# A change to a kernel

A Trainium2 kernel in Tile. Each change is traced through the code before it is run; then its result is given, and at the end why.

## The inputs

From the reference program:

~~~python
D_MODEL = 1024
BATCH = 1
SEQ = 1024
DEPTH = 1
GRID_W = 64
CTX_LEN = 256
N_FOURIER_GROUPS = 4
FOURIER_GROUP_DIM = 128
FOURIER_WIDTH = N_FOURIER_GROUPS * FOURIER_GROUP_DIM
DN_HEADS = 8
DN_HEAD_DIM = 128
DN_WIDTH = DN_HEADS * DN_HEAD_DIM
DN_CONV = 3
DN_CHUNK = 64
N_DIR = 2
N_BRANCH = 2
D_FF = 2816
FFN_CONV = 3
NORM_EPS = 1e-6
L2_EPS = 1e-6
OFF_F = 0
OFF_Q = OFF_F + FOURIER_WIDTH
OFF_K = OFF_Q + DN_WIDTH
OFF_V = OFF_K + DN_WIDTH
OFF_Z = OFF_V + DN_WIDTH
OFF_B = OFF_Z + DN_WIDTH
OFF_A = OFF_B + N_DIR * DN_HEADS
OFF_G = OFF_A + N_DIR * DN_HEADS
IN_WIDTH = OFF_G + N_BRANCH * D_MODEL
kernel_name = "hybrid_fourier_deltanet_convffn_dit"
_drawn_inputs = setup_inputs
def setup_inputs(seed: int = 0) -> dict:
    key = jax.random.key(seed)
    ks = jax.random.split(key, 24)
    nrm = lambda k, shape, scale: jax.random.normal(k, shape, jnp.float32) * scale
    gain = lambda k, n: 1.0 + nrm(k, (DEPTH, n), 0.02)
    x = nrm(ks[0], (BATCH, SEQ, D_MODEL), 1.0)
    c = nrm(ks[1], (BATCH, D_MODEL), 1.0)
    ctx = nrm(ks[2], (BATCH, CTX_LEN, D_MODEL), 1.0)
    c_ctx = nrm(ks[3], (D_MODEL,), 1.0)
    w_ada = nrm(ks[4], (DEPTH, D_MODEL, 6 * D_MODEL), 0.5 * D_MODEL ** -0.5)
    b_ada = nrm(ks[5], (DEPTH, 6 * D_MODEL), 0.01)
    norm_pre_mix = gain(ks[6], D_MODEL)
    norm_post_mix = gain(ks[7], D_MODEL)
    norm_pre_ffn = gain(ks[8], D_MODEL)
    norm_post_ffn = gain(ks[9], D_MODEL)
    w_in = nrm(ks[10], (DEPTH, D_MODEL, IN_WIDTH), D_MODEL ** -0.5)
    conv_qkv = nrm(ks[11], (DEPTH, DN_CONV, 3 * DN_WIDTH), DN_CONV ** -0.5)
    a_log = jnp.log(jax.random.uniform(ks[12], (DEPTH, N_DIR, DN_HEADS), jnp.float32, 1.0, 16.0))
    dt = jnp.exp(jax.random.uniform(ks[13], (DEPTH, N_DIR, DN_HEADS), jnp.float32,
                                    math.log(1e-3), math.log(1e-1)))
    dt_bias = dt + jnp.log(-jnp.expm1(-dt))
    dn_norm = gain(ks[14], DN_HEAD_DIM)
    w_fourier = nrm(ks[15], (DEPTH, FOURIER_WIDTH, D_MODEL), FOURIER_WIDTH ** -0.5)
    w_dn = nrm(ks[16], (DEPTH, DN_WIDTH, D_MODEL), DN_WIDTH ** -0.5)
    w_out = nrm(ks[17], (DEPTH, D_MODEL, D_MODEL), D_MODEL ** -0.5)
    w_up = nrm(ks[18], (DEPTH, D_MODEL, 2 * D_FF), D_MODEL ** -0.5)
    conv_ffn = nrm(ks[19], (DEPTH, FFN_CONV, FFN_CONV, D_FF), 1.0 / FFN_CONV)
    w_down = nrm(ks[20], (DEPTH, D_FF, D_MODEL), D_FF ** -0.5)
    return {"x": x, "c": c, "ctx": ctx, "c_ctx": c_ctx, "w_ada": w_ada, "b_ada": b_ada,
            "norm_pre_mix": norm_pre_mix, "norm_post_mix": norm_post_mix,
            "norm_pre_ffn": norm_pre_ffn, "norm_post_ffn": norm_post_ffn,
            "w_in": w_in, "conv_qkv": conv_qkv, "a_log": a_log, "dt_bias": dt_bias,
            "dn_norm": dn_norm, "w_fourier": w_fourier, "w_dn": w_dn, "w_out": w_out,
            "w_up": w_up, "conv_ffn": conv_ffn, "w_down": w_down}
def setup_inputs(seed=0):
    import zlib
    import numpy as np
    out = dict(_drawn_inputs(seed))
    spreads = {}
    factors = {'ctx': 7.279,
     'c_ctx': 8.0,
     'b_ada': 3.65,
     'norm_pre_mix': 6.765,
     'norm_post_mix': 8.0,
     'norm_pre_ffn': 23.582,
     'norm_post_ffn': 32.267,
     'dn_norm': 8.0}
    for name, (base, spread) in spreads.items():
        noise = np.random.default_rng([zlib.crc32(name.encode()), seed]).standard_normal(out[name].shape)
        drawn = base * np.exp(spread * noise) if base else spread * noise
        out[name] = __import__('jax').numpy.asarray(drawn.astype(out[name].dtype))
    for name, factor in factors.items():
        out[name] = (out[name] * factor).astype(out[name].dtype)
    return out
~~~

## The kernel

This version passes the check below. Parts that the changes do not touch are left out, as marked.

~~~python
import heapq
import math
import numpy as np
import concourse.bass as bass
import concourse.tile as tile
from concourse import mybir
F32 = mybir.dt.float32
F32R = mybir.dt.float32r
AF = mybir.ActivationFunctionType
ALU = mybir.AluOpType
PSUM = bass.MemoryType.PSUM
DRAM = bass.MemoryType.DRAM
P = 128
T = 1024
TC = 256
D = 1024
KT = D // P
NH = 8
NF = 4
DFF = 2816
NC_FF = DFF // P
EPS = 1e-6
# ... lines 23 to 28 stand in the diff
    out, cur = [], None
    for tok in side.replace("(", " ( ").replace(")", " ) ").split():
        if tok == "(":
            cur = []
        elif tok == ")":
            out.append(cur)
            cur = None
        elif cur is None:
            out.append([tok])
        else:
            cur.append(tok)
    return out
def _rearranged(arr, pattern, sizes):
    lhs, rhs = (_groups(p_) for p_ in pattern.split("->"))
    dims, names = [], []
    for g, n in zip(lhs, arr.shape):
        known = math.prod(sizes[x] for x in g if x in sizes)
        for x in g:
            dims.append(sizes[x] if x in sizes else n // known if len(g) > 1 else n)
            names.append(x)
    arr = arr.reshape(dims).transpose([names.index(x) for g in rhs for x in g])
    flat, i = [], 0
    for g in rhs:
        flat.append(math.prod(arr.shape[i:i + len(g)]))
# ... lines 53 to 83 stand in the diff
        self.slot, self.arr, self.dtype, self.chain, self.region = slot, arr, dtype, chain, region
    @property
    def shape(self):
        return self.arr.shape
# ... lines 88 to 94 stand in the diff
        new, shared = _rearranged(self.arr, pattern, sizes)
        return self._next(new, ("rearrange", (pattern,), sizes), None if shared else self.arr)
    def broadcast_to(self, shape):
        return self._next(np.broadcast_to(self.arr, shape), ("broadcast_to", (list(shape),), {}))
    def bitcast(self, dtype):
        return self._next(self.arr, ("bitcast", (dtype,), {}), dtype=dtype)
    def resolve(self):
        ap = self.slot.get()
        for name, args, kw in self.chain:
# ... lines 104 to 122 stand in the diff
        self.prog, self.name, self.real = prog, name, real
# ... lines 124 to 130 stand in the diff
    try:
        return np.shares_memory(a, b, max_work=2000)
    except Exception:
        return True
class Program:
    LAT = {("PE", "DVE"): 200, ("PE", "ACT"): 200, ("DVE", "PE"): 256, ("ACT", "PE"): 281}
    def __init__(self, tc):
# ... lines 138 to 150 stand in the diff
        n = math.prod(shape[1:])
        ins = [x for x in list(args[1:]) + list(kw.values()) if isinstance(x, View)]
        psum = any(v.slot.space == PSUM for v in ins)
        if eng == "PE":
            if method == "transpose":
                return args[1].shape[0] * 2 / 2.4
            rhs = args[2]
            n = max(math.prod(rhs.shape[1:]), math.prod(args[1].shape[1:]))
            return n * (1 if rhs.dtype == F32R and n >= 256 else 4) / 2.4 + 2
        if eng == "DVE":
            if method == "reciprocal":
                return 65 + 6.3 * n
            ptr = any(v.shape[-1] == 1 and v.arr.size <= P for v in ins) and method in ("tensor_scalar", "scalar_tensor_tensor")
            fast = method in ("tensor_copy", "tensor_scalar") and not psum and out.slot.space != PSUM
            return 66 + n / (1.92 if fast else 0.96) + (61 if ptr else 0)
        if eng == "ACT":
            aps = any(isinstance(kw.get(x), View) for x in ("scale", "bias", "accum_out"))
            return (51 if psum else 93) + n * 0.833 + (93 if aps else 0)
        if eng == "POOL":
            if method == "memset":
                return 36 + 0.83 * n
            if kw.get("op") == ALU.pow:
                return 300 + 165 * n
            if method == "tensor_copy":
                return 119 + 3.33 * n
            if method == "affine_select":
                return 1060
            return 140 + 2.12 * n
        run = 1
        view = out if isinstance(out, View) else args[1]
        if isinstance(view, View):
            a_ = view.arr
            for d in range(a_.ndim - 1, -1, -1):
                if a_.shape[d] > 1 and a_.strides[d] != run:
                    break
                run *= a_.shape[d]
# ... lines 187 to 255 stand in the diff
        todo, order = [o for o in nodes if not left[o]], []
        while todo:
            o = todo.pop()
            order.append(o)
            for q in o.succs:
                left[q] -= 1
                if not left[q]:
                    todo.append(q)
# ... lines 264 to 293 stand in the diff
                if can[n]:
                    t = free[n]
                elif wait[n]:
                    t = max(free[n], wait[n][0][0])
                else:
                    continue
                if best is None or t < best[0]:
                    best = (t, n)
            t, n = best
            while wait[n] and wait[n][0][0] <= t + AHEAD:
                _, c, o = heapq.heappop(wait[n])
                heapq.heappush(can[n], (-o.rank, c, o))
            o = heapq.heappop(can[n])[2]
            t = max(t, o.ready)
            o.start = t
# ... lines 309 to 340 stand in the diff
        if o.eng == q.eng and o.eng != "SP":
            return 0.0 if o.eng == "PE" else 127.0
# ... lines 343 to 367 stand in the diff
    wst = pool("wst", bufs=3)
    def cload(name, shape=None, src=None):
        src = a[name] if src is None else src
        t = const.tile(list(shape or src.shape), F32, name=f"c_{name}")
        sp.dma_start(t, src)
        return t
    def ps(tag, shape, name):
        return psum.tile(shape, F32, tag=tag, name=name, bufs=2 if tag == "pp" else 1)
    rota = [["pp"], 0]
    def bank(shape, name):
        rota[1] += 1
        return ps(rota[0][rota[1] % len(rota[0])], shape, name)
    cc = cload("cc")
    ident = cload("ident", src=a["cst"][:, 0:128])
# ... lines 382 to 387 left out
    ve.tensor_scalar(convw, convw, 0.5, None, op0=ALU.mult)
    def split_half(src, h, l, name, eng=None):
        w = wst.tile([P, HALF], F32, tag="w", name=f"w_{name}", bufs=2)
        sp.dma_start(w, src)
        split(h, l, w, se, eng)
    def weights(src, name, eng=None):
        parts = []
        for o in range(0, src.shape[-1], HALF):
            h = wst.tile([P, HALF], F32R, tag="h", name=f"h_{name}{o}")
            l = wst.tile([P, HALF], F32R, tag="l", name=f"l_{name}{o}")
            split_half(src[:, o:o + HALF], h, l, f"{name}{o}", eng)
            parts.append((h, l))
# ... lines 400 to 404 left out
    def product(pt, wl, rhs, nk=KT):
# ... lines 406 to 418 left out
        (eng_l or ve).tensor_tensor(l, src, h.bitcast(F32), op=ALU.subtract)
# ... lines 420 to 422 left out
    dp = pool("delta", bufs=1, side="right")
    bufs = {"qT": 2, "kT": 3, "F": 2, "LT": 4, "th": 2,
            "N": 4, "qh": 2, "S": 4, "R": 2, "vt": 3}
    dp.sizes = {None: T, "th": HALF, "CL": HALF, "K1": HALF, "K2": HALF, "BT": HALF, "tmp": 256,
                "S": P, "R": P, "vt": P}
    def dt(tag, name, shape=(P, T), dtype=F32):
        return dp.tile(list(shape), dtype, tag=tag, name=name, bufs=bufs.get(tag, 1))
    s = const.tile([P, KT, 2], F32, name="silu_c")
    th = dt("vt", "tanh_c", (P, KT, 2))
    se.activation(th, cc, AF.Tanh, scale=0.5)
    ve.tensor_scalar(s, cc, 0.5, None, op0=ALU.mult)
    ve.scalar_tensor_tensor(s, th, 1.0, s, op0=ALU.add, op1=ALU.mult)
    def rms(xt, name, junk):
        ss = const.tile([P, 1], F32, tag="ss", name=f"ss_{name}", bufs=4)
        se.activation(junk, xt, AF.Square, accum_out=ss)
        ve.tensor_scalar(ss, ss, 1.0 / D, EPS, op0=ALU.mult, op1=ALU.add)
        po.tensor_tensor(ss, ss, mhalf[:, 0:1], op=ALU.pow)
        return ss
    def normed(src, name, tags):
        xs = []
        for i, tag in enumerate(tags):
            xt = dt(tag, f"{name}{i}")
            sp.dma_start(xt, src[i * P:(i + 1) * P, :])
            ss = rms(xt, f"{name}{i}", dt("kn", f"junk_{name}{i}"))
            ve.tensor_scalar(xt, xt, ss, None, op0=ALU.mult)
            xs.append(xt)
        return xs
    def transposed(xn, k, name, tag):
        pt = ps(tag, [P, HALF], f"tr_{name}{k}")
        for i, x_ in enumerate(xn):
            te.transpose(pt[:, i * P:(i + 1) * P], x_[:, k * P:(k + 1) * P], ident)
        return pt
    XY = ("X0", "X1", "Y0", "Y1")
    hcp = pool("hc", bufs=1, side="right")
    hcH = [hcp.tile([P, 4, TC], F32R, name=f"hcH{i}") for i in range(2)]
    hcL = [hcp.tile([P, 4, TC], F32R, name=f"hcL{i}") for i in range(2)]
    xc = [dt(("vn", "GR")[i], f"xc{i}", (P, 4, TC)) for i in range(2)]
    cs = normed(a["ctx"], "ctx", ["LT", "LT"])
    for k in range(KT):
        ve.tensor_copy(xc[k // 4][:, k % 4, :], transposed(cs, k, "c", XY[k % 4])[:, 0:TC])
    mod = const.tile([P, 16, 2], F32, name="mod")
    bada = const.tile([P, 16], F32, name="bada")
    sp.dma_start(bada, a["bada"])
    pm_ = ps("pm", [P, 16, 2], "modp")
    for k in range(KT):
        for half in range(2):
            w = dt("N", f"wada{k}_{half}")
            sp.dma_start(w, a["w_ada"][k * P:(k + 1) * P, half * 1024:(half + 1) * 1024])
            for j in range(8):
                te.matmul(pm_[:, half * 8 + j, :], w[:, j * P:(j + 1) * P], s[:, k, :],
                          start=k + half + j == 0, stop=k == KT - 1 and half * 8 + j == 15)
# ... lines 474 to 480 stand in the diff
        split(hcH[k // 4][:, k % 4, :], hcL[k // 4][:, k % 4, :], xt)
    def hidden_x():
        for g in range(2):
            hs = slice(g * HALF, (g + 1) * HALF)
            xs = normed(a["x"][hs, :], f"x{g}", (["LT"] * 4, ["F", "F", "qh", "qh"])[g])
            for k in range(KT):
                pt = transposed(xs, k, f"x{g}", XY[k % 4])
                xt = dt("th", f"xm{k}{g}", (P, HALF))
                se.activation(xt, pt, AF.Identity, scale=mod[:, 8 + k, 0:1], bias=mod[:, k, 0:1])
                split(hH[k][:, hs], hL[k][:, hs], xt, ve, (ve, po)[k % 2])
# ... lines 491 to 499 left out
    def decays():
        ba = dt("CL", "ba", (P, NCH, 32))
        wba = weights(a["wi"][0], "ba")
        rows = dt("qT", "barows", (32, T))
        rowc = dt("K2", "barowc", (32, TC))
        pt = ps("pp", [P, HALF], "ba_c")
        product(pt[:, 0:TC], wba, hc)
        ve.tensor_copy(rowc, pt[0:32, 0:TC])
        for g in range(2):
            pt = ps("pp", [P, HALF], f"ba_x{g}")
            product(pt, wba, hxh(g))
            ve.tensor_copy(rows[:, g * HALF:(g + 1) * HALF], pt[0:32, :])
        bat = ps("pd", [P, NCH, 32], "bat")
        for c in range(NCH):
            src = rows[:, c * P:(c + 1) * P] if c < 8 else rowc[:, (c - 8) * P:(c - 7) * P]
# ... lines 515 to 527 left out
        ve.tensor_scalar(e_, e_, 1.0, None, op0=ALU.add)
# ... lines 529 to 534 left out
        ve.scalar_tensor_tensor(y, y, 0.0, e_, op0=ALU.max, op1=ALU.add)
        ve.scalar_tensor_tensor(gl_, y, -1.0, alog.rearrange("p (o i) -> p o i", o=1).broadcast_to([P, NCH, 16]),
                                op0=ALU.mult, op1=ALU.mult)
        gps = ps("pd", [P, 4, 80], "gps")
# ... lines 539 to 556 left out
        gtp = ps("pd", [80, 2, P], "gtp")
# ... lines 558 to 595 left out
        ve.tensor_scalar(rk, squares(src, name, ("pd", "pd")), EPS, None, op0=ALU.add)
# ... lines 597 to 600 left out
        ve.tensor_scalar(qn, squares(src, name, ("pd", "pd")), P * EPS, P * EPS * EPS, op0=ALU.mult, op1=ALU.add)
# ... lines 602 to 607 left out
        ve.tensor_tensor(bk, cols(beta), rkb, op=ALU.mult)
        ve.tensor_tensor(b2, bk, rkb, op=ALU.mult)
# ... lines 610 to 631 left out
            pt = ps("pd", [P, 4, P], f"kk_{name}{g}")
# ... lines 633 to 648 left out
                pt = ps("pd", [P, 4, P], f"qkp_{name}{g}")
# ... lines 650 to 681 left out
    def merge_blocks(name, LTs, bk, k2):
# ... lines 683 to 686 left out
        for t_ in (nf, nb):
# ... lines 688 to 693 left out
        pa = ps("pm", [P, NU, 32], f"pa_{name}")
        for u in range(NU):
            for q in range(2):
                lo, hi = bnd[2 * q], bnd[2 * q + 1]
# ... lines 698 to 707 left out
        pb = ps("pm", [P, NU, 32], f"pb_{name}")
        for u in range(NU):
            for q in range(2):
                lo, hi = bnd[2 * q], bnd[2 * q + 1]
                te.matmul(pb[lo, u, :], f1[lo, u, :], am[lo, u, :], start=True, stop=True)
                te.matmul(pb[hi, u, :], b2_[hi, u, :], am[hi, u, :], start=True, stop=True)
        for q in range(2):
            lo, hi = bnd[2 * q], bnd[2 * q + 1]
            se.activation(nf[lo, :, hi], pb[lo], AF.Copy)
            ve.tensor_copy(nb[hi, :, lo], pb[hi])
        pc = ps("pm", [P, NU, 32], f"pc_{name}")
# ... lines 719 to 723 left out
        pd_ = ps("pm", [P, NU, 64], f"pdd_{name}")
# ... lines 725 to 729 left out
        pe_ = ps("pm", [P, NU, 64], f"pee_{name}")
# ... lines 731 to 751 left out
            pt = ps("pp", [P, HALF], f"pc{which}_{h}")
# ... lines 753 to 766 left out
    def step(name, d, S, kT, kn, vn, N, c1, egl_, etl_, qh=None, QKT=None, oo=None, add=False, last=False):
# ... lines 768 to 797 left out
    def prepare_ctx(p, kT, rk, qT, qn):
        made = {}
# ... lines 800 to 814 left out
    def scan_ctx(p, kT, rk, qT, qn, vT, co, cols, fl, N):
        kn, vn = tokens(kT, vT, f"c{p}")
        c1, eglc, etlc = co[3], cols(egl), cols(etl)
        for hh in range(4):
            S = [None, None]
# ... lines 820 to 867 left out
    def scan_head(h, kT, rk, qT, qn, vT, co, cols, fl, N):
# ... lines 869 to 877 left out
        S = []
        for d in range(2):
            s0 = dt_s(f"S0_{h}{d}")
# ... lines 881 to 896 left out
        pt = ps("Y1", [8, P], f"rst{h}")
# ... lines 898 to 903 left out
    def side(kind, n):
# ... lines 905 to 907 left out
        def keep(g, hs, pt):
# ... lines 909 to 911 left out
            t_ = dt("th", f"{kind}h{n}{g}", (P, HALF))
# ... lines 913 to 915 left out
            else:
                se.activation(t_, pt, AF.Tanh, scale=0.5)
                sp.dma_start(gd[int(kind[1]), n, :, hs], t_)
        proj_rows(wl, hxh, f"{kind}_{n}", keep)
    stages = [(f"c{p}", kq_ctx, v_ctx, prepare_ctx, scan_ctx, p) for p in range(2)]
    stages += [(f"x{h}", kq_head, v_head, prepare_head, scan_head, h) for h in range(NH)]
    made, vals, prep, blocks, merged = {}, {}, {}, {}, {}
# ... lines 923 to 928 left out
    def project_kq(i):
        made[i] = stages[i][1](stages[i][5])
# ... lines 931 to 934 left out
    def ready_up(i):
        prep[i] = stages[i][3](stages[i][5], *made[i])
# ... lines 937 to 940 left out
    def merge(i):
        co, _, fl = prep[i]
        merged[i] = merge_blocks(stages[i][0], fl[1], co[2], blocks.pop(i))
    rest = [("z", h) for h in range(NH)] + [(f"g{e}", k) for k in range(KT) for e in (1, 0)]
    def sides(n):
        for _ in range(min(n, len(rest))):
            side(*rest.pop(0))
    project_kq(0)
    hidden_x()
    decays()
# ... lines 951 to 962 stand in the diff
    for i, (name, _, _, _, scan, n) in enumerate(stages):
        ready_up(i + 1)
        co, cols, fl = prep.pop(i)
        scan(n, *made.pop(i), vals.pop(i), co, cols, fl, merged.pop(i))
# ... lines 967 to 972 left out
        if i >= 8:
            side("f", 2 * i - 16)
            side("f", 2 * i - 15)
    ffd = dram.tile([NF, P, T], F32, name="ffd")
    cosn = [dt("F", f"cos{i}", (P, 2, HALF)) for i in range(2)]
# ... lines 978 to 989 left out
    for g4 in range(NF):
# ... lines 991 to 994 left out
        rev = ft[:, T - 1:HALF:-1]
# ... lines 996 to 1000 left out
        for e in range(2):
            pt = ps(("pd", "pm")[e], [P, 4, P], f"dft{g4}{e}")
            for i in range(4):
                te.matmul(pt[:, i, :], fold[:, e, i * P:(i + 1) * P], (cd, sd)[e], start=True, stop=True)
            se.activation(gh[:, e], pt, AF.Copy)
        pt = ps("pd", [1, P], f"mid{g4}")
        te.matmul(pt, ft[:, HALF:HALF + 1], cd, start=True, stop=True)
        mid = dt("R", f"mid{g4}", (1, P))
        ve.tensor_copy(mid, pt)
        pb_ = ps("pd", [P, HALF], f"dfb{g4}")
        for i in range(4):
            te.matmul(pb_, gh[:, 1, i, :], sinn[i // 2][:, i % 2, :], start=i == 0, stop=i == 3)
        bs = dt("K1", f"bs{g4}", (P, HALF))
        se.activation(bs, pb_, AF.Copy)
        pa_ = ps("pm", [P, HALF], f"dfa{g4}")
        for i in range(4):
            te.matmul(pa_, gh[:, 0, i, :], cosn[i // 2][:, i % 2, :], start=i == 0, stop=False)
        te.matmul(pa_, mid, alt, start=False, stop=True)
        fo = dt("GR", f"fo{g4}")
        ve.tensor_tensor(fo[:, 0:HALF], pa_, bs, op=ALU.subtract)
        ve.tensor_tensor(fo[:, T - 1:HALF:-1], pa_[:, 1:HALF], bs[:, 1:HALF], op=ALU.add)
        sp.dma_start(ffd[g4, :, 0:HALF], fo[:, 0:HALF])
        sp.dma_start(ffd[g4, :, HALF + 1:T], fo[:, HALF + 1:T])
# ... lines 1024 to 1031 stand in the diff
    mp = pool("mH", bufs=17, side="right")
    def m_tile(p_, name, dtype=F32R):
        return p_.tile([P, HALF], dtype, tag="m", name=name)
    def half_rows(tiles):
        return lambda g: (lambda k: (tiles[k][0][:, g * HALF:(g + 1) * HALF], tiles[k][1][:, g * HALF:(g + 1) * HALF]))
    ozp = pool("oz", bufs=1, side="right")
    oz = [(ozp.tile([P, T], F32R, name=f"ozH{h}"), ozp.tile([P, T], F32R, name=f"ozL{h}")) for h in range(NH)]
    zt = pool("zt", bufs=2, side="right")
    dn = const.tile([P, 1], F32, name="dnw")
    sp.dma_start(dn, a["dn"])
    def gated(h, g):
        hs = slice(g * HALF, (g + 1) * HALF)
        rb, ot, hz, tz = (zt.tile([P, HALF], F32, tag=t_, name=f"{t_}{h}{g}") for t_ in ("rb", "ot", "hz", "tz"))
# ... lines 1045 to 1047 left out
        ve.tensor_tensor(ot, ot, rb, op=ALU.mult)
        se.activation(tz, hz, AF.Tanh)
        ve.scalar_tensor_tensor(hz, tz, 1.0, hz, op0=ALU.add, op1=ALU.mult)
        ve.scalar_tensor_tensor(hz, hz, dn, ot, op0=ALU.mult, op1=ALU.mult)
        split(oz[h][0][:, hs], oz[h][1][:, hs], hz, se, po)
    def gate_product(kind, n):
        e = int(kind[1])
        wl = weights(a["wi"][(37, 45)[e] + n], f"g{e}_{n}")
        def keepg(g, hs, pt):
            t_ = zt.tile([P, HALF], F32, tag="gs", name=f"gs{e}{n}{g}")
            se.activation(t_, pt, AF.Tanh, scale=0.5)
            sp.dma_start(gd[e, n, :, hs], t_)
        proj_rows(wl, hxh, f"g{e}_{n}", keepg)
    for h in range(NH):
        for _ in range(-(-len(rest) // (NH - h))):
            gate_product(*rest.pop(0))
# ... lines 1064 to 1072 left out
        for lo, hi in ((0, HALF), (HALF + 1, T)):
# ... lines 1074 to 1093 left out
            pt = ps("pd", [1, HALF], f"ada2_{i}{g}")
# ... lines 1095 to 1102 left out
                pq = ps("pd", [P, 4], f"ada2t_{i}{g}")
# ... lines 1104 to 1112 left out
    for k in range(KT):
        wl = weights(a["wd"][k], f"d{k}")
        def used(g, hs, pt):
# ... lines 1116 to 1128 left out
    for k in range(KT):
        wl = weights(a["wf"][k], f"wf{k}")
        def usef(g, hs, pt):
            t_ = gt.tile([P, HALF], F32, tag="t", name=f"tf{k}{g}")
# ... lines 1133 to 1141 left out
        h_, l_ = wop.tile([P, D], F32R, name=f"woH{k}"), wop.tile([P, D], F32R, name=f"woL{k}")
        fill(h_, l_, a["wo"][k * P:(k + 1) * P, :], f"wo{k}")
        wo.append((h_, l_))
    close(gt)
    close(fp)
    x1d = dram.tile([T, D], F32, name="x1d")
    wp = pool("wp", bufs=2, side="right")
    g1r = wp.tile([P, D], F32, name="g1r", bufs=1)
    sp.dma_start(g1r, grow[0:1, :].broadcast_to([P, D]))
    h2H, h2L = [[None] * 2 for _ in range(KT)], [[None] * 2 for _ in range(KT)]
    def post(y2, res, grow_, name, pl, tags=("jk", "pt"), nb=2):
        sq = const.tile([P, 2], F32, tag="sq", name=f"sq_{name}", bufs=4)
        for g in range(2):
            se.activation(pl.tile([P, HALF], F32, tag=tags[0], name=f"jk_{name}{g}", bufs=nb), y2[g], AF.Square,
                          accum_out=sq[:, g:g + 1])
        ve.tensor_tensor(sq[:, 0:1], sq[:, 0:1], sq[:, 1:2], op=ALU.add)
        ve.tensor_scalar(sq[:, 0:1], sq[:, 0:1], 1.0 / D, EPS, op0=ALU.mult, op1=ALU.add)
        po.tensor_tensor(sq[:, 1:2], sq[:, 0:1], mhalf[:, 0:1], op=ALU.pow)
        for g in range(2):
            hs = slice(g * HALF, (g + 1) * HALF)
            t_ = pl.tile([P, HALF], F32, tag=tags[1], name=f"pt_{name}{g}", bufs=nb)
            ve.scalar_tensor_tensor(t_, y2[g], sq[:, 1:2], grow_[:, hs], op0=ALU.mult, op1=ALU.mult)
            ve.tensor_tensor(res[:, hs], res[:, hs], t_, op=ALU.add)
    xn = []
    for t in range(8):
        xt = wp.tile([P, D], F32, tag="xt", name=f"xr{t}", bufs=6)
        sp.dma_start(xt, a["x"][t * P:(t + 1) * P, :])
        pts = [bank([P, HALF], f"wo{t}{g}") for g in range(2)]
        n = 0
        for k in range(KT):
            ts_ = slice((t % 4) * P, (t % 4 + 1) * P)
            for m_, w_ in ((mH[k][t // 4], wo[k][0]), (mH[k][t // 4], wo[k][1]), (mL[k][t // 4], wo[k][0])):
                for g in range(2):
                    te.matmul(pts[g], m_[:, ts_], w_[:, g * HALF:(g + 1) * HALF], start=n == 0, stop=n == 23)
# ... lines 1176 to 1183 stand in the diff
        if t % 4 == 3:
            g = t // 4
            def dst(k):
                h2H[k][g] = m_tile(mp, f"h2H{k}{g}")
                h2L[k][g] = m_tile(lp, f"h2L{k}{g}")
                return h2H[k][g], h2L[k][g]
            for k in range(KT):
                pt = transposed(xn[-4:], k, f"h2{g}", ("pd", "pm")[k % 2])
                hh = wp.tile([P, HALF], F32, tag="hh", name=f"hh{k}{g}")
                se.activation(hh, pt, AF.Identity, scale=mod2[:, 8 + k:9 + k], bias=mod2[:, k:k + 1])
# ... lines 1194 to 1201 stand in the diff
    fpl = pool("ffn", bufs=2, side="right")
    cf = fpl.tile([P, NC_FF, 9], F32, name="cf", bufs=1)
    sp.dma_start(cf, a["cf"])
    ve.tensor_scalar(cf, cf, 0.5, None, op0=ALU.mult)
    apad = [fpl.tile([P, GR + 2, GW + 2], F32, name=f"apad{i}", bufs=1) for i in range(2)]
    for t_ in apad:
        po.memset(t_, 0.0)
    def h2(g):
        return lambda k: (h2H[k][g], h2L[k][g])
    def up_a(c):
# ... lines 1212 to 1216 left out
        acc = fpl.tile([P, GR, GW], F32, tag="acc", name=f"acc{c}")
# ... lines 1218 to 1224 left out
        th_ = fpl.tile([P, T], F32, tag="th", name=f"th{c}", bufs=1)
        se.activation(th_, acc, AF.Tanh)
        ve.scalar_tensor_tensor(acc, th_, 1.0, acc, op0=ALU.add, op1=ALU.mult)
        return acc
    def up_u(c, acc):
        wl = weights(a["wu"][NC_FF + c], f"uu{c}")
        gH = fpl.tile([P, T], F32R, tag="gH", name=f"gH{c}", bufs=4)
        gL = fpl.tile([P, T], F32R, tag="gL", name=f"gL{c}", bufs=4)
# ... lines 1233 to 1238 left out
    def down(first, gs, i0):
        ws = []
        for i in range(len(gs)):
            h_, l_ = dwp.tile([P, D], F32R, tag="h", name=f"wdH{i0 + i}"), dwp.tile([P, D], F32R, tag="l", name=f"wdL{i0 + i}")
            fill(h_, l_, a["wn"][(i0 + i) * P:(i0 + i + 1) * P, :], f"wn{i0 + i}")
            ws.append((h_, l_))
        for t in range(8):
            pts = [ps(f"{'XY'[g]}{t % 2}", [P, HALF], f"dn{i0}_{t}{g}") for g in range(2)]
            n, last = 0, 3 * len(gs) - 1
            ts_ = slice(t * P, (t + 1) * P)
            for i in range(len(gs)):
                for m_, w_ in ((gs[i][0], ws[i][0]), (gs[i][0], ws[i][1]), (gs[i][1], ws[i][0])):
                    for g in range(2):
                        te.matmul(pts[g], m_[:, ts_], w_[:, g * HALF:(g + 1) * HALF], start=n == 0, stop=n == last)
                    n += 1
            for g in range(2):
                hs = slice(g * HALF, (g + 1) * HALF)
                if first:
                    se.activation(y2[t][:, hs], pts[g], AF.Copy)
                else:
                    ve.tensor_tensor(y2[t][:, hs], y2[t][:, hs], pts[g], op=ALU.add)
    rota[0] = ["pp"]
    accs, gs, gi, i0 = {}, [], 0, 0
    for c in range(NC_FF + 1):
        if c < NC_FF:
            accs[c] = up_a(c)
        if c >= 1:
            gs.append(up_u(c - 1, accs.pop(c - 1)))
            if len(gs) == groups[gi]:
                down(gi == 0, gs, i0)
                i0 += len(gs)
                gs, gi = [], gi + 1
    g2r = fpl.tile([P, D], F32, tag="th", name="g2r", bufs=1)
    sp.dma_start(g2r, grow[1:2, :].broadcast_to([P, D]))
# ... lines 1273 to 1279 stand in the diff
    ident = np.eye(P)
    upper = (j[:, None] <= j[None, :]).astype(np.float64)
    lower = (j[:, None] >= j[None, :]).astype(np.float64)
    ang = 2 * np.pi * ((j[:, None] * j[None, :]) % P) / P
    sc = 1.0 / math.sqrt(T * P)
    cst = np.concatenate([ident, upper, lower, np.cos(ang) * sc, np.sin(ang) * sc], 1)
    t = np.arange(HALF)
    an = 2 * np.pi * ((t[:, None] * t[None, :]) % T) / T
# ... lines 1288 to 1291 left out
def _layout(i):
# ... lines 1293 to 1296 left out
    col = lambda v: np.ascontiguousarray(v.reshape(-1, P).T)
    w_in = f("w_in")[0]
    order = [w_in[:, 4608:4736]]
    for h in range(NH):
        for base in (1536, 2560, 512):
            order.append(w_in[:, base + h * P:base + (h + 1) * P])
    order += [w_in[:, 0:512], w_in[:, 3584:4608], w_in[:, 4640:6688]]
    arr = {
        "x": f("x")[0], "ctx": f("ctx")[0],
        "cc": np.ascontiguousarray(np.stack([f("c")[0].reshape(KT, P).T, f("c_ctx").reshape(KT, P).T], -1)),
# ... lines 1307 to 1312 left out
        "dn": f("dn_norm")[0].reshape(P, 1),
        "wf": ctile(f("w_fourier")[0]), "wd": ctile(f("w_dn")[0]), "wo": f("w_out")[0],
        "wu": ctile(f("w_up")[0]), "wn": f("w_down")[0],
        "cf": np.ascontiguousarray(f("conv_ffn")[0].reshape(9, NC_FF, P).transpose(2, 1, 0)),
# ... lines 1317 to 1331 stand in the diff
    arrays = _layout(inputs)
    nc = _build(arrays)
    r = _run(nc, [{f"in_{k}_dram": v for k, v in arrays.items()}], core_ids=[0])
    return r.results[0]["out_0_dram"].reshape(1, T, D)
~~~

## The check

Each version is built for the chip and then run in the instruction-level simulator with its race detector on. The run must end, and the outputs must be finite and agree with the reference within bounds. A version can fail by a data race, a semaphore race, a deadlock, NaN or inf, wrong values, a read of memory that it has not written, or a refusal by the build. The simulator fills memory that was never written with NaN and refuses most reads of bytes that still belong to an earlier tile. Tile gives a tile its slot at its first write; tiles of one tag take their slots in the order in which the code first writes them, while other ready work may be reordered; a deadlock over slots is found when the kernel is built. The race detector takes semaphore waits and drains, with what follows from them, as order. Queue order serves between TensorE's matmuls and transposes, except in the row-tile case below; on another engine it does not order a compute instruction's write after an earlier compute instruction's read, whatever the distance. It also counts as data races, when nothing orders them, two engines on one PSUM bank and 32-partition quadrant, reads included; two matmuls from different row tiles of one tiling mode into one bank and quadrant; and two Pool instructions in which different Q7 cores both read or both write the same 16 partitions, the cores being counted from each operand's start partition. A wait on an engine's compute instruction covers its earlier compute instructions. Most reads of SBUF or PSUM bytes last written under another tensor's name are refused, padding included.

## Change 1, to the kernel above

~~~diff
--- before.py
+++ after.py
@@ -23,6 +23,7 @@
 SIDES = (2, 2, 1, 1, 1, 1, 1, 1, 1, 1)
 AHEAD = 50
 HALF = 512
+WORDS = 53200
 GW = 64
 GR = T // GW
 def _groups(side):
@@ -53,31 +54,18 @@
         i += len(g)
     new = arr.reshape(flat)
     return new, np.may_share_memory(new, arr)
+class Region:
+    def __init__(self, size):
+        self.size, self.addr, self.tile, self.memory = size, None, None, {}
 class Slot:
-    def __init__(self, pool, key, bufs, args, kw, shape):
-        self.pool, self.key, self.bufs, self.args, self.kw = pool, key, bufs, args, kw
+    def __init__(self, prog, space, region, shape, dtype, name):
+        self.prog, self.space, self.region, self.shape, self.dtype, self.name = prog, space, region, shape, dtype, name
         self.arr = np.empty(shape, np.int8)
-        self.tile, self.reads, self.writes, self.ops, self.gate = None, [], [], [], None
+        self.tile, self.reads, self.writes, self.first = None, [], [], []
+        self.used = []
     def get(self):
         if self.tile is None:
-            shape, dtype = self.args
-            fixed = self.prog.fixed.get(self.key)
-            if fixed is None:
-                self.tile = self.pool.tile(shape, dtype, **self.kw)
-            else:
-                i = self.turn % len(fixed)
-                if not isinstance(fixed[i], tuple):
-                    fixed[i] = (fixed[i](), dtype)
-                t = fixed[i]
-                assert t[1] == dtype
-                if self.space == DRAM:
-                    self.tile = t[0]
-                else:
-                    self.tile = t[0][0:shape[0], 0:math.prod(shape[1:])]
-                    if len(shape) > 2:
-                        names = "abcd"[:len(shape) - 1]
-                        self.tile = self.tile.rearrange(f"p ({' '.join(names)}) -> p {' '.join(names)}",
-                                                        **dict(zip(names, shape[1:])))
+            self.tile = self.prog.place(self)
         return self.tile
 class View:
     def __init__(self, slot, arr, dtype, chain=(), region=None):
@@ -88,7 +76,8 @@
     def span(self):
         return self.arr if self.region is None else self.region
     def _next(self, arr, step, region=None, dtype=None):
-        return View(self.slot, arr, dtype or self.dtype, self.chain + (step,), self.region if self.region is not None else region)
+        return View(self.slot, arr, dtype or self.dtype, self.chain + (step,),
+                    self.region if self.region is not None else region)
     def __getitem__(self, i):
         return self._next(self.arr[i], ("__getitem__", (i,), {}))
     def rearrange(self, pattern, **sizes):
@@ -104,19 +93,26 @@
             ap = getattr(ap, name)(*args, **kw)
         return ap
 class Pool:
-    def __init__(self, prog, pool, name, bufs, space):
-        self.prog, self.pool, self.name, self.bufs, self.space = prog, pool, name, bufs, space
-        self.sizes = {None: HALF} if space == PSUM else {}
+    def __init__(self, prog, name, bufs, space, side):
+        self.prog, self.name, self.bufs, self.space, self.side = prog, name, bufs, space, side
+        self.sizes, self.tags, self.turn, self.owned = {}, {}, {}, []
+    def region(self, size):
+        r = Region(size)
+        self.owned.append(r)
+        return r
     def tile(self, shape, dtype, tag=None, name=None, bufs=None):
-        n = bufs or self.bufs
-        kw = {"name": name}
-        if tag is not None:
-            kw["tag"] = tag
-        if bufs is not None:
-            kw["bufs"] = bufs
-        slot = Slot(self.pool, None if tag is None else (self.name, tag), n, (list(shape), dtype), kw, tuple(shape))
-        slot.prog, slot.space, slot.size = self.prog, self.space, self.sizes.get(tag, self.sizes.get(None))
-        self.prog.made(slot)
+        size = math.prod(shape[1:])
+        if tag is None:
+            region = self.region(size)
+        else:
+            if tag not in self.tags:
+                self.tags[tag] = [self.region(self.sizes.get(tag, size)) for _ in range(bufs or self.bufs)]
+            i = self.turn.get(tag, 0)
+            self.turn[tag] = i + 1
+            region = self.tags[tag][i % len(self.tags[tag])]
+            region.size = max(region.size, size)
+        slot = Slot(self.prog, self.space, region, tuple(shape), dtype, name)
+        self.prog.slots.append(slot)
         return View(slot, slot.arr, dtype)
 class Engine:
     def __init__(self, prog, name, real):
@@ -124,7 +120,10 @@
     def __getattr__(self, method):
         return lambda *args, **kw: self.prog.record(self, method, args, kw)
 class Op:
-    __slots__ = ("eng", "method", "args", "kw", "cost", "preds", "succs", "n", "ready", "rank", "start", "slot", "done")
+    __slots__ = ("eng", "method", "args", "kw", "cost", "preds", "succs", "n", "ready", "rank", "start", "at", "ins")
+    def __init__(self, eng=None, method=None, args=(), kw=None, n=-1, cost=0.0):
+        self.eng, self.method, self.args, self.kw, self.n, self.cost = eng, method, args, kw, n, cost
+        self.preds, self.succs, self.ready, self.start = {}, [], 0.0, None
 def _meet(a, b):
     if not np.may_share_memory(a, b):
         return False
@@ -138,13 +137,50 @@
         self.tc, nc = tc, tc.nc
         self.eng = {n: Engine(self, n, e) for n, e in (("PE", nc.tensor), ("DVE", nc.vector), ("ACT", nc.scalar),
                                                        ("POOL", nc.gpsimd), ("SP", nc.sync))}
-        self.ops, self.tags, self.turns, self.fixed, self.recording = [], {}, {}, {}, False
-    def made(self, slot):
-        if slot.key is not None:
-            slot.turn = self.turns.get(slot.key, 0)
-            self.turns[slot.key] = slot.turn + 1
-            if self.recording:
-                self.tags.setdefault(slot.key, []).append(slot)
+        self.ops, self.slots, self.events, self.live = [], [], [], []
+    def pool(self, name, bufs=1, space=None, side="left"):
+        p = Pool(self, name, bufs, space, side)
+        if space is None:
+            self.events.append((True, p))
+        return p
+    def close(self, p):
+        self.events.append((False, p))
+    def lay_out(self):
+        stacks = {"left": [], "right": []}
+        self.words = top = 0
+        for opened, p in self.events:
+            mine = stacks[p.side]
+            if not opened:
+                assert mine.pop() is p
+                continue
+            at = sum(r.size for q in mine for r in q.owned)
+            mine.append(p)
+            for r in p.owned:
+                r.addr = at if p.side == "left" else WORDS - at - r.size
+                at += r.size
+            used = sum(r.size for st in stacks.values() for q in st for r in q.owned)
+            assert used <= WORDS, (p.name, used, [(q.name, sum(r.size for r in q.owned)) for st in stacks.values() for q in st])
+    def place(self, slot):
+        r, shape = slot.region, slot.shape
+        if slot.space == DRAM:
+            if r.tile is None:
+                r.tile = self.real[DRAM].tile(list(shape), slot.dtype, name=slot.name)
+            return r.tile
+        if slot.space == PSUM:
+            if r.tile is None:
+                r.tile = self.real[PSUM].tile([P, HALF], F32, name=slot.name)
+            t, at = r.tile, 0
+        else:
+            if slot.dtype not in r.memory:
+                self.count += 1
+                r.memory[slot.dtype] = self.tc.nc.alloc_sbuf_tensor_at(
+                    f"m{self.count}", [P, r.size], slot.dtype, offset=self.base + r.addr * 4, align_bytes=4).ap()
+            t, at = r.memory[slot.dtype], 0
+        t = t[0:shape[0], at:at + math.prod(shape[1:])]
+        if len(shape) > 2:
+            names = "abcd"[:len(shape) - 1]
+            t = t.rearrange(f"p ({' '.join(names)}) -> p {' '.join(names)}", **dict(zip(names, shape[1:])))
+        return t
     def cost(self, eng, method, args, kw):
         out = args[0] if args else kw["out"]
         shape = out.shape
@@ -187,69 +223,64 @@
         total = math.prod(shape) * 4
         return max(60.0, total / 359.0 * (1 if run * 4 >= 512 else 2))
     def record(self, engine, method, args, kw):
-        if not self.recording:
-            return self.issue(engine, method, args, kw)
-        op = Op()
-        op.eng, op.method, op.args, op.kw = engine.name, method, args, kw
-        op.preds, op.succs, op.n, op.done = {}, [], len(self.ops), False
-        op.cost = self.cost(engine.name, method, args, kw)
+        op = Op(engine.name, method, args, kw, len(self.ops), self.cost(engine.name, method, args, kw))
         out = args[0] if args else kw["out"]
-        outs = [v for v in (out, kw.get("accum_out")) if isinstance(v, View)]
-        ins = [v for k_, v in list(enumerate(args[1:])) + list(kw.items())
-               if isinstance(v, View) and k_ not in ("out", "accum_out")]
-        for v in ins:
-            self.access(op, v, False)
-        for v in outs:
-            self.access(op, v, True)
+        for k_, v in list(enumerate(args[1:])) + list(kw.items()):
+            if isinstance(v, View) and k_ not in ("out", "accum_out"):
+                self.access(op, v, False)
+        for v in (out, kw.get("accum_out")):
+            if isinstance(v, View):
+                self.access(op, v, True)
         self.ops.append(op)
     def access(self, op, view, write):
         slot = view.slot
         span = slot.arr if slot.space == PSUM else view.span()
         hit = False
-        if slot.space != DRAM or not write:
-            for o, a_ in slot.writes:
-                if o is not op and _meet(a_, span):
-                    op.preds[o] = True
-                    hit = True
+        for o, a_ in slot.writes if slot.space != DRAM or not write else ():
+            if o is not op and _meet(a_, span):
+                op.preds[o] = hit = True
+        for o, a_ in slot.reads if write or slot.space == PSUM else ():
+            if o is not op and (write or o.eng != op.eng) and _meet(a_, span):
+                op.preds[o] = hit = True
         if write:
-            for o, a_ in slot.reads:
-                if o is not op and _meet(a_, span):
-                    op.preds[o] = True
-                    hit = True
             if span.size == slot.arr.size and slot.space != DRAM:
                 slot.writes, slot.reads = [], []
             slot.writes.append((op, span))
         else:
             slot.reads.append((op, span))
-        if not hit and not any(o is op for o, _ in slot.ops):
-            slot.ops.append((op, True))
-        else:
-            slot.ops.append((op, False))
+        if not hit:
+            slot.first.append(op)
+        slot.used.append(op)
+    def gates(self):
+        nodes, live, last = [], [], {}
+        for slot in self.slots:
+            if not slot.used:
+                continue
+            g, r = Op(), slot.region
+            if slot.space is None:
+                lo, hi = r.addr, r.addr + r.size
+                old = [e for e in live if e[0] < hi and lo < e[1]]
+                live = [e for e in live if not (lo <= e[0] and e[1] <= hi)]
+                live.append((lo, hi, slot, g))
+            else:
+                old = [last[r]] if r in last else []
+                last[r] = (0, 0, slot, g)
+            for _, _, s_, g_ in old:
+                g.preds[g_] = True
+                for o in s_.used:
+                    g.preds[o] = True
+            for o in slot.first:
+                if o not in g.preds:
+                    o.preds[g] = True
+            nodes.append(g)
+        return nodes
     def issue(self, engine, method, args, kw):
         real = lambda v: v.resolve() if isinstance(v, View) else v
         return getattr(engine.real, method)(*[real(v) for v in args], **{k_: real(v) for k_, v in kw.items()})
-    def flush(self):
-        ops, nodes = self.ops, []
-        for slots in self.tags.values():
-            gate = None
-            for i, slot in enumerate(slots):
-                if not slot.ops:
-                    continue
-                g = Op()
-                g.eng, g.cost, g.preds, g.succs, g.n, g.done = None, 0.0, {}, [], -1, False
-                if gate is not None:
-                    g.preds[gate] = True
-                if i >= slot.bufs:
-                    for o, _ in slots[i - slot.bufs].ops:
-                        g.preds[o] = True
-                for o, first in slot.ops:
-                    if first:
-                        o.preds[g] = True
-                gate = g
-                nodes.append(g)
-        nodes += ops
+    def schedule(self):
+        ops = self.ops
+        nodes = self.gates() + ops
         for o in nodes:
-            o.preds = {p_: True for p_ in o.preds if not p_.done}
             for p_ in o.preds:
                 p_.succs.append(o)
         left = {o: len(o.preds) for o in nodes}
@@ -264,30 +295,27 @@
         assert len(order) == len(nodes), "the recorded order cannot be met"
         for o in reversed(order):
             o.rank = o.cost + max((q.rank + self.lat(o, q) for q in o.succs), default=0.0)
-            o.ready = 0.0
         left = {o: len(o.preds) for o in nodes}
         free = {n: 0.0 for n in self.eng}
         wait, can = {n: [] for n in self.eng}, {n: [] for n in self.eng}
-        count, dma = 0, 0.0
+        count, dma, hw = 0, 0.0, 0.0
         issued = []
-        def release(o):
-            nonlocal count
-            work = [o]
-            while work:
-                o_ = work.pop()
-                if o_.eng is None:
-                    for q in o_.succs:
-                        settle(q, o_.ready, o_, work)
-                else:
-                    count += 1
-                    heapq.heappush(wait[o_.eng], (o_.ready, count, o_))
-        def settle(q, t, o, work):
+        def settle(q, t, work):
             q.ready = max(q.ready, t)
             left[q] -= 1
             if not left[q]:
                 work.append(q)
-        for o in [o for o in nodes if not left[o]]:
-            release(o)
+        def release(work):
+            nonlocal count
+            while work:
+                o = work.pop()
+                if o.eng is None:
+                    for q in o.succs:
+                        settle(q, o.ready, work)
+                else:
+                    count += 1
+                    heapq.heappush(wait[o.eng], (o.ready, count, o))
+        release([o for o in nodes if not left[o]])
         for _ in range(len(ops)):
             best = None
             for n in self.eng:
@@ -309,32 +337,50 @@
             issued.append(o)
             if n == "SP":
                 free[n] = t + 60
-                dma = max(dma, t + 1200) + o.cost
+                hw = max(hw, t + 50) + 460
+                dma = max(dma, hw + 700) + o.cost
                 end = dma
             else:
                 free[n] = end = t + o.cost
             work = []
             for q in o.succs:
-                settle(q, end + self.lat(o, q), o, work)
-            for q in work:
-                release(q)
+                settle(q, end + self.lat(o, q), work)
+            release(work)
         self.span = max(free.values())
-        for key, slots in self.tags.items():
-            if key not in self.fixed:
-                s0 = slots[0]
-                shape = s0.args[0] if s0.space == DRAM else [P, s0.size or max(math.prod(s_.args[0][1:]) for s_ in slots)]
-                make = lambda i, s0=s0, shape=shape, key=key: lambda: s0.pool.tile(
-                    shape, s0.args[1], name=f"{key[0]}_{key[1]}_{i}", bufs=1)
-                self.fixed[key] = [make(i) for i in range(s0.bufs)]
-        with self.tc.manual_schedule():
-            for o in issued:
-                self.issue(self.eng[o.eng], o.method, o.args, o.kw)
-        for o in ops:
-            o.done = True
-        for slots in self.tags.values():
-            for s_ in slots:
-                s_.ops = []
-        self.ops = []
+        return issued
+    def run(self):
+        self.lay_out()
+        issued = self.schedule()
+        tc = self.tc
+        self.real = {s: tc.alloc_tile_pool(name=n, bufs=1, space=s) for n, s in (("banks", PSUM), ("spill", DRAM))}
+        self.base, self.count = -(-tc.nc.sbuf_base // 32) * 32, 0
+        wait = mybir.DependencyInfo(mybir.DependencyClass.Sync, mybir.DependencyReason.DATA)
+        before = {}
+        with tc.manual_schedule():
+            for i, o in enumerate(issued):
+                o.at, o.ins = i, self.issue(self.eng[o.eng], o.method, o.args, o.kw).ins
+                needed, near = self.waits(o, before)
+                tc.declare_no_dep(o.ins, group="ops", keep=needed, reason="followed by operation")
+                tc.add_to_no_dep_group("ops", o.ins)
+                before[o.eng] = o.ins
+                for p in near:
+                    tc.add_manual_dep(o.ins, p.ins.name, wait)
+        for p in list(self.real.values())[::-1]:
+            p.release()
+    def waits(self, o, before):
+        last, found, every = {}, [], []
+        for g in o.preds:
+            for p in g.preds if g.eng is None else (g,):
+                if p.eng is None:
+                    continue
+                every.append(p.ins)
+                if p.eng == "SP":
+                    found.append(p)
+                elif p.eng != o.eng and (p.eng not in last or last[p.eng].at < p.at):
+                    last[p.eng] = p
+        if o.eng in before:
+            every.append(before[o.eng])
+        return every, set(found) | set(last.values())
     def lat(self, o, q):
         if q.eng is None or o.eng is None:
             return 0.0
@@ -343,25 +389,13 @@
         if o.eng == "SP":
             return 1900.0 if q.eng != "SP" else 900.0
         return self.LAT.get((o.eng, q.eng), 200.0)
-def body(tc, a, out, upto=99, dbg=None):
-    live, prog = [], Program(tc)
-    def pool(name, **kw):
-        p = tc.alloc_tile_pool(name=name, **kw)
-        live.append(p)
-        return Pool(prog, p, name, kw.get("bufs", 1), kw.get("space"))
-    def close(p):
-        live.remove(p.pool)
-        p.pool.release()
-    layer(prog, a, out, pool, close, upto, dbg)
-    for p in live[::-1]:
-        p.release()
-def layer(prog, a, out, pool, close, upto, dbg):
+def body(tc, a, out):
+    prog = Program(tc)
+    layer(prog, a, out)
+    prog.run()
+def layer(prog, a, out):
     te, ve, se, po, sp = (prog.eng[n] for n in ("PE", "DVE", "ACT", "POOL", "SP"))
-    prog.recording = True
-    dbg = dbg or {}
-    def dump(name, ap):
-        if name in dbg:
-            sp.dma_start(dbg[name], ap)
+    pool, close = prog.pool, prog.close
     const = pool("const", bufs=1)
     dram = pool("dram", bufs=1, space=DRAM)
     psum = pool("psum", bufs=2, space=PSUM)
@@ -474,7 +508,6 @@
     ve.tensor_tensor(mod, pm_, bada.rearrange("p (i o) -> p i o", o=1).broadcast_to([P, 16, 2]), op=ALU.add)
     for c in range(2):
         ve.scalar_tensor_tensor(mod[:, 8:16, c], mod[:, 8:16, c], 1.0, gpre[:, 0:8], op0=ALU.add, op1=ALU.mult)
-    dump("mod", mod)
     for k in range(KT):
         xt = xc[k // 4][:, k % 4, :]
         se.activation(xt, xt, AF.Identity, scale=mod[:, 8 + k, 1:2], bias=mod[:, k, 1:2])
@@ -951,12 +984,9 @@
     project_v(0)
     project_kq(1)
     project_v(1)
-    prog.flush()
     close(hcp)
     dp2 = pool("delta2", bufs=1, side="right")
-    for i in range(4):
-        prog.fixed[("delta", "F")].append(lambda i=i: dp2.pool.tile([P, T], F32, name=f"F2_{i}"))
-    bufs["F"] = 6
+    dp.tags["F"] += [dp2.region(T) for _ in range(4)]
     ready_up(0)
     invert(0)
     merge(0)
@@ -1024,8 +1054,6 @@
     pt = ps("pd", [P, NF], "dftn")
     te.matmul(pt, cd, asum, start=True, stop=True)
     ve.tensor_copy(fcol, pt)
-    prog.flush()
-    prog.recording = False
     close(dp2)
     close(dp)
     rota[0] = ["pp", "pp", "X0", "X1", "Y0", "Y1"]
@@ -1176,8 +1204,6 @@
                 n += 1
         post(pts, xt, g1r, f"o{t}", wp)
         sp.dma_start(x1d[t * P:(t + 1) * P, :], xt)
-        if "x1" in dbg:
-            sp.dma_start(dbg["x1"][t * P:(t + 1) * P, :], xt)
         ss = rms(xt, f"n2_{t}", wp.tile([P, D], F32, tag="junk", name=f"junk2_{t}", bufs=1))
         ve.tensor_scalar(xt, xt, ss, None, op0=ALU.mult)
         xn.append(xt)
@@ -1194,8 +1220,6 @@
                 split(*dst(k), hh, ve, po)
     close(wp)
     close(wop)
-    if upto < 6:
-        return
     yp = pool("y2", bufs=1)
     y2 = [yp.tile([P, D], F32, name=f"y2_{t}") for t in range(8)]
     dwp = pool("wd", bufs=3)
@@ -1273,7 +1297,7 @@
     for t in range(8):
         xt = fpl.tile([P, D], F32, tag="acc", name=f"xo{t}")
         sp.dma_start(xt, x1d[t * P:(t + 1) * P, :])
-        post([y2[t][:, 0:HALF], y2[t][:, HALF:D]], xt, g2r, f"f{t}", fpl, ("gH", "gL"), 4)
+        post([y2[t][:, 0:HALF], y2[t][:, HALF:D]], xt, g2r, f"f{t}", fpl, ("jk", "pt"), 1)
         sp.dma_start(out[t * P:(t + 1) * P, :], xt)
 def _consts():
     j = np.arange(P)
@@ -1317,15 +1341,14 @@
     }
     arr.update(_consts())
     return {k: np.ascontiguousarray(v) for k, v in arr.items()}
-def _build(arrays, upto=99, dbg=None):
+def _build(arrays):
     import concourse.bacc as _bacc
     nc = _bacc.Bacc("TRN2", target_bir_lowering=False, num_devices=1)
     args = {k: nc.dram_tensor(f"in_{k}_dram", v.shape, mybir.dt.from_np(v.dtype), kind="ExternalInput").ap()
             for k, v in arrays.items()}
     o = nc.dram_tensor("out_0_dram", (T, D), F32, kind="ExternalOutput").ap()
-    dd = {k: nc.dram_tensor(f"dbg_{k}", s, F32, kind="ExternalOutput").ap() for k, s in (dbg or {}).items()}
     with tile.TileContext(nc) as tc:
-        body(tc, args, o, upto, dd)
+        body(tc, args, o)
     return nc
 def kernel(**inputs):
     from concourse.bass_utils import run_bass_kernel_spmd as _run
~~~

### Trace

1. Hunks in order.
- `WORDS = 53200`: size of a hand-managed SBUF arena, in 4-byte words.
- `Region`, `Slot`: a slot points at a region, and `get` calls `prog.place`.
- `_next`: line break only.
- `Pool.tile`: tags rotate over `bufs` regions, each sized to its largest tile.
- `Op`: gains `at`, `ins`.
- `Program`: `lay_out` stacks the pools left and right, and `place` creates raw SBUF tensors, PSUM tiles and DRAM tiles.
- `record`, `access`: always record, and PSUM reads by two engines are now ordered.
- `gates` replaces the tag gates with address-overlap gates.
- `schedule`: `release`, `settle` and the DMA cost are reshaped.
- `run`, `waits`: issue with `declare_no_dep` and `add_manual_dep`.
- `body`, `layer`: debug dumps, `upto` and both `flush()` calls are removed.
- Tag `F` grows by four regions of `dp2`.
- The final `post` uses new tags `("jk", "pt")` with one buffer each.
- `_build`: debug arguments are removed.

2. Arena size. 53200 × 4 = 212,800 bytes per partition. The Trainium skill, "SBUF — State Buffer", gives 224 KiB active less 16 KiB of scratch, which is 229,376 − 16,384 = 212,992 bytes. The margin is small, and rounding `sbuf_base` up to 32 costs at most 31. The value of `sbuf_base` is not printed. `jk` and `pt` add 2 × 2,048 bytes to `ffn`. The pool totals checked by `assert used <= WORDS` depend on lines left out, so that sum cannot be formed.

3. Layout. `lay_out` runs after all recording, so `region.size = max(region.size, size)` is final when addresses are set. Can `const` grow into its neighbour through later tags such as `ss` and `sq`? No: `at = sum(r.size ...)` uses the complete `owned` lists. `assert mine.pop() is p` needs stack order. `close(hcp)` pops the top above `dp`, and `close(dp2)` precedes `close(dp)`. The later opens and closes are partly left out.

4. Tag `F`. `bufs` gives two regions, and the turns before the extension are the two `"F"` tiles of `normed` (turns 0 and 1), plus any in omitted lines. After it, the index is `i % 6`. Can a wrap hit a live tile? The old code also took `self.turn % len(fixed)` over six entries. The new gates go by address, so reuse waits on the true previous holder. The `dp2` regions lie over the freed `hcp` words, and `old = [e for e in live if e[0] < hi and lo < e[1]]` picks up the `hcH` and `hcL` slots. That overlap is gated.

5. PSUM. Tags are `pp` × 2, `pm`, `pd`, `X0`, `X1`, `Y0`, `Y1`: eight regions, each one real `[P, HALF]` F32 tile, so eight banks. The new clause `slot.space == PSUM ... o.eng != op.eng` orders the ScalarE read `pb[lo]` against the VectorE read `pb[hi]`. No bank gains a second simultaneous engine.

6. Tensor names. `r.memory[slot.dtype]` creates one raw tensor `m{count}` per region and dtype. All tiles of a region with one dtype share a name, so Tile sees reuse as accesses to one tensor. A second dtype or an overlapping region gives another name, which each new slot must write before it reads; `h.bitcast(F32)` starts from the slot's own tensor. The old final `post` put F32 tiles in the F32R tags `gH` and `gL`, and the new tags avoid that mix.

7. Which waits does `run` create? For each op, `needed` is every direct predecessor, every user found through one gate, and the previous instruction on the engine. `declare_no_dep(..., keep=needed)` drops Tile's own edges to the group except those. `near` gets an explicit `Sync` edge and holds every SP predecessor plus the latest predecessor per other engine. The line `elif p.eng != o.eng` excludes same-engine compute predecessors. These are ordered only where Tile itself drew an edge, and raw tensors under different names give it no common access history.

8. Gate traversal. `for p in g.preds if g.eng is None else (g,)` followed by `if p.eng is None: continue` descends one level only. `gates` removes an entry once a new slot covers it: `live = [e for e in live if not (lo <= e[0] and e[1] <= hi)]`. The chain `g.preds[g_] = True` orders the model, but produces no semaphore wait. Does the wait on the middle slot cover older users? For a first op of the middle slot that itself waited, through those waits; a wait on a compute instruction also covers its engine's earlier compute instructions. Take tag `vt`, three regions of 128 words: `tanh_c` has shape (P, 8, 2) and touches 16 words. When a small tile sits between two large ones, the next large writer waits on the small tile's users, whose first writer waited on the earlier users on other engines. That chain holds across engines and has a gap on the same engine.

9. Same engine, same name. `ss` rotates over four regions, and `ve.tensor_scalar(xt, xt, ss, ...)` reads it. Four turns later `se.activation(..., accum_out=ss)` writes it on another engine, so `near` covers it. For `pt` with one buffer, VectorE writes `t_`, reads it in `tensor_tensor`, and rewrites it at g = 1. The reader is in `s_.used` and therefore in `keep`, and the name is the same, so Tile's edge survives. That pair closes on `every.append(p.ins)`.

10. Same engine, different name. The removed `p.pool.release()` made a new pool's tiles wait on all accessors of the freed bytes. Now `close` only appends an event. Right-side pools all stack down from `WORDS`. After `close(dp)`, `mp` takes 17 × 512 = 8,704 words from the top and `oz` takes 16 × 1,024 = 16,384 below it, both over `dp` words, and `zt` follows. `split(oz[h][0]..., hz, se, po)` first-writes `ozH` on ScalarE, and the old `dp` tiles there had ScalarE readers such as `se.activation(junk, xt, AF.Square, accum_out=ss)` in `rms`. After `close(wp)`, `fpl` reopens on the right, and `po.memset(t_, 0.0)` on `apad` is a first write on Pool with no data inputs. Its only predecessor is its gate. Earlier holders of right-side words include `hh`, read on Pool in `split(*dst(k), hh, ve, po)`. Where the words coincide, the memset has no manual edge to that read and no Tile edge under a shared name. The check does not count queue order for a write after a read on these engines. An indirect chain could order them, such as a wait on a later instruction that itself waited on the reader. For `hh` of the last trip (k = 7, g = 1), its users are the ScalarE writer, the VectorE reader and, last, the Pool reader, so no chain exists through the other two. Exact addresses depend on omitted pools (`lp`, `wop`), so this one pair is not proved.

11. DRAM. `x1d` reads take the SP writers through `slot.writes`, and `found.append(p)` gives each a `Sync` edge regardless of engine. Spill reads are ordered.

12. Forecast. No cycle shows: every added edge points to an op already issued. A refusal for space is possible on the small margin and the unseen totals, and would come first, but no printed line establishes it. The gap in `waits` follows from printed code: same-engine compute reuse across names gets no manual edge, and the whole layer now passes through it at every pool change and dtype switch. One unordered pair among those many reuses is likely, so the forecast is a data race.

Verdict before the run: it fails with a data race (chance of passing: 30 in 100).

### Result

The version passed the check.

## Why change 1 passed

A near version deadlocked:

~~~text
DeadlockException: Deadlock detected!
Tile modr_pp_109 (needed by I-110, InstMatmult from kernel.py::277) is waiting for a slot of tag 'modr_pp' (without tag= or offset=, a tile's tag is its name) of pool 'banks' (bufs=1); all of that tag's slots are held by modr_pp_106.
If the tiles on a line above must be live at the same time, raise bufs= for their tag or give some of them another tag.
  line 1338, in kernel: nc = _build(arrays)
  line 1332, in _build: with tile.TileContext(nc) as tc:
~~~

From that version to this one (the hunks that bear on the fault; 4 others are left out):

~~~diff
--- before.py
+++ after.py
@@ -350,13 +352,34 @@
         self.lay_out()
         issued = self.schedule()
-        pools = [self.tc.alloc_tile_pool(name=n, bufs=1, **kw) for n, kw in
-                 (("arena", {}), ("banks", {"space": PSUM}), ("spill", {"space": DRAM}))]
-        self.real = {PSUM: pools[1], DRAM: pools[2]}
-        self.arena = pools[0].tile([P, WORDS], F32, name="arena")
-        with self.tc.manual_schedule():
-            for o in issued:
-                self.issue(self.eng[o.eng], o.method, o.args, o.kw)
-        for p in pools[::-1]:
+        tc = self.tc
+        self.real = {s: tc.alloc_tile_pool(name=n, bufs=1, space=s) for n, s in (("banks", PSUM), ("spill", DRAM))}
+        self.base, self.count = -(-tc.nc.sbuf_base // 32) * 32, 0
+        wait = mybir.DependencyInfo(mybir.DependencyClass.Sync, mybir.DependencyReason.DATA)
+        before = {}
+        with tc.manual_schedule():
+            for i, o in enumerate(issued):
+                o.at, o.ins = i, self.issue(self.eng[o.eng], o.method, o.args, o.kw).ins
+                needed, near = self.waits(o, before)
+                tc.declare_no_dep(o.ins, group="ops", keep=needed, reason="followed by operation")
+                tc.add_to_no_dep_group("ops", o.ins)
+                before[o.eng] = o.ins
+                for p in near:
+                    tc.add_manual_dep(o.ins, p.ins.name, wait)
+        for p in list(self.real.values())[::-1]:
             p.release()
+    def waits(self, o, before):
+        last, found, every = {}, [], []
+        for g in o.preds:
+            for p in g.preds if g.eng is None else (g,):
+                if p.eng is None:
+                    continue
+                every.append(p.ins)
+                if p.eng == "SP":
+                    found.append(p)
+                elif p.eng != o.eng and (p.eng not in last or last[p.eng].at < p.at):
+                    last[p.eng] = p
+        if o.eng in before:
+            every.append(before[o.eng])
+        return every, set(found) | set(last.values())
     def lat(self, o, q):
         if q.eng is None or o.eng is None:
@@ -475,17 +498,12 @@
     bada = const.tile([P, 16], F32, name="bada")
     sp.dma_start(bada, a["bada"])
-    rows = [ps(t_, [2, HALF], f"modr_{t_}") for t_ in ("pd", "pm", "pp", "pp")]
+    pm_ = ps("pm", [P, 16, 2], "modp")
     for k in range(KT):
         for half in range(2):
             w = dt("N", f"wada{k}_{half}")
             sp.dma_start(w, a["w_ada"][k * P:(k + 1) * P, half * 1024:(half + 1) * 1024])
-            for j in range(2):
-                te.matmul(rows[half * 2 + j], s[:, k, :], w[:, j * HALF:(j + 1) * HALF], start=k == 0, stop=k == KT - 1)
-    pm_ = ps("pm", [P, 16, 2], "modp")
-    for q in range(4):
-        mr = dt("th", f"modrow{q}", (2, HALF))
-        ve.tensor_copy(mr, rows[q])
-        for j in range(4):
-            te.transpose(pm_[:, q * 4 + j, :], mr[:, j * P:(j + 1) * P], ident[0:2, 0:2])
+            for j in range(8):
+                te.matmul(pm_[:, half * 8 + j, :], w[:, j * P:(j + 1) * P], s[:, k, :],
+                          start=k + half + j == 0, stop=k == KT - 1 and half * 8 + j == 15)
     ve.tensor_tensor(mod, pm_, bada.rearrange("p (i o) -> p i o", o=1).broadcast_to([P, 16, 2]), op=ALU.add)
     for c in range(2):
~~~

The weakest printed spot is `r.tile = self.real[PSUM].tile([P, HALF], F32, name=slot.name)` in pool `banks`, which has `bufs=1`. Each region takes one real tile and reuses it to the end. The rule comes from the message: without `tag=`, a tile's tag is its name. The eight regions therefore need eight different names.

The near version opened both `pp` regions with `f"modr_{t_}"` over `("pd", "pm", "pp", "pp")`. Both were named `modr_pp`, so `modr_pp_109` waited for the single slot held by `modr_pp_106`. This version has only `pm_ = ps("pm", [P, 16, 2], "modp")` there. The printed `pp` names differ by call (`ba_c`, `ba_x{g}`, `pc{which}_{h}`), and the build found no clash. No hunk shown changes the `place` line, so only the names protect it.

For SBUF reuse, `near` gives a `Sync` edge to every SP predecessor and to the latest one on each other engine. `every.append(p.ins)` keeps Tile's edges to all users behind a gate, including those on the same engine. Same-engine reuse under another name is likely ordered by those kept edges or by cross-engine chains. The run shows no race but not which mechanism orders it. On the chip: not run.

The trace in hindsight. Step 7 asserted that "raw tensors under different names give it no common access history". No printed line supports this, and `keep=needed` lists those users. Step 8's example does not show its gap: `tanh_c` is the first `vt` tile, so no large tile comes before it.

Step 10 never counted its pair. From the base of `wp` come `g1r` (1,024 words), `xt` (6,144), `jk`, `pt` and `junk` (1,024 each), so `hh` starts at 10,240. `fpl` opens at that base or nearer the top, since only closes and left-side pools intervene. `cf` (198) and two `apad` (1,188 each) end at 2,574, so the memsets cannot touch `hh`.

For `ozH`, the step missed a chain: the ScalarE write waits on VectorE's `hz`, which waited on `se.activation(tz, hz, AF.Tanh)` and so covers the ScalarE instructions issued before that Tanh. Whether every old reader of those words is among them is not printed.

Step 12 then forecast a race with no proved pair. Step 5 counted eight banks but never compared tile names, and step 12's "No cycle shows" ignored waits for slots.

To carry over. When a kernel lays out its own SBUF regions, add up the offsets of a suspected pair and follow the cross-engine chains before forecasting a race. When long-lived tiles come from a `bufs=1` pool without `tag=`, check that their names all differ.
